# A change to a kernel

A Trainium2 kernel in raw Bass. Each change is traced through the code before it is run; then its result is given, and at the end why.

## The inputs

From the reference program:

~~~python
D_MODEL = 1024
BATCH = 1
SEQ = 256
DEPTH = 2
HEAD_DIM = 64
A_HEADS = D_MODEL // 256
B_HEADS = D_MODEL // 256
C_HEADS = D_MODEL // 128
A_WIDTH = A_HEADS * HEAD_DIM
B_WIDTH = B_HEADS * HEAD_DIM
C_WIDTH = C_HEADS * HEAD_DIM
D_MIX = A_WIDTH + B_WIDTH + C_WIDTH
CHUNK = 128
LN_EPS = 1e-5
RW_DECAY_LORA = 64
RW_A_LORA = 64
RW_GATE_LORA = 128
GN_EPS = 64e-5
C_KV_GROUPS = 2
C_Q_PER_GROUP = C_HEADS // C_KV_GROUPS
C_KV_WIDTH = C_KV_GROUPS * HEAD_DIM
CMP_BLOCK = 32
CMP_STRIDE = 16
CMP_HIDDEN = 2 * HEAD_DIM
SLC_BLOCK = 64
SLC_TOPK = 16
WINDOW = 512
Q_BLOCK = 128
NEG_INF = -1e30
FORCE = 1e4
ROPE_THETA = 500000.0
ROPE_DIM = HEAD_DIM // 4
D_FF = 2816
N_EXPERTS = 8
TOP_K = 2
PLE_DIM = 256
RMS_EPS = 1e-6
N_DENSE = (DEPTH + 1) // 2
N_MOE = DEPTH // 2
A_SIZES = (A_WIDTH, A_WIDTH)
B_SIZES = (B_WIDTH, B_WIDTH, B_WIDTH, RW_DECAY_LORA, RW_A_LORA, RW_GATE_LORA)
C_SIZES = (C_WIDTH,) + (C_KV_WIDTH,) * 6 + (3 * C_HEADS,)
A_COLS = 2 * A_WIDTH
N_MIXERS = 4
def setup_inputs(seed=0):
    out = dict(first_inputs(seed))
    for name, value in second_inputs(seed + 1).items():
        if name != "x":
            out[name + "_2"] = value
    return out
def setup_inputs(seed=0):
    import zlib
    import numpy as np
    out = dict(_drawn_inputs(seed))
    spreads = {}
    factors = {'router_b': 2.801,
     'ada_b_2': 3.617,
     'fox_fb_2': 28.376,
     'pool_scale_2': 3.31,
     'ret_gn_g_2': 3.85,
     'conv_b_2': 8.0,
     'conv_ln_g_2': 3.672,
     'conv_ln_b_2': 42.986}
    for name, (base, spread) in spreads.items():
        noise = np.random.default_rng([zlib.crc32(name.encode()), seed]).standard_normal(out[name].shape)
        drawn = base * np.exp(spread * noise) if base else spread * noise
        out[name] = __import__('jax').numpy.asarray(drawn.astype(out[name].dtype))
    for name, factor in factors.items():
        out[name] = (out[name] * factor).astype(out[name].dtype)
    return out
~~~

## The kernel

This version passes the check below. Parts that the changes do not touch are left out, as marked.

~~~python
import contextlib
import math
import numpy as np
import concourse.bass as bass
from concourse import mybir
from concourse.mybir import EngineType
F32 = mybir.dt.float32
I32 = mybir.dt.int32
ALU = mybir.AluOpType
ACT = mybir.ActivationFunctionType
AXX = mybir.AxisListType.X
WORKERS = (EngineType.PE, EngineType.Activation, EngineType.DVE)
P = 128
SEQ, D = 256, 1024
NT = SEQ // P
KD = D // P
HD = 64
FF = 2816
FB = FF // P
# ... lines 20 to 22 left out
NSLOT = 11
NWALK = 4
COLS = SLOT // KD
# ... lines 26 to 39 left out
class Queue:
# ... lines 41 to 44 left out
        self.count, self.met, self.before, self.key = {}, {}, None, f"start_{self.name}"
        self.ins, self.unsignalled = None, False
    def part(self, stage):
        self.close()
        self.key = f"{stage}_{self.name}"
# ... lines 50 to 54 left out
    def wait_ge(self, *signals):
        self.close()
        if not self.book.counting:
            for s in signals:
                self.until(*self.book.value[s])
# ... lines 60 to 62 left out
    def __call__(self, op, *args, **kw):
        self.close()
        if self.ordered and self.before is not None:
# ... lines 66 to 69 left out
    def then_inc(self, signal):
        assert self.unsignalled
        self.unsignalled = False
        n = self.count[self.key] = self.count.get(self.key, 0) + 1
        if not self.book.counting:
            self.ins.then_inc(self.book.sem(self.key), 1)
            assert signal is None or self.book.value[signal] == (self.key, n), signal
        elif signal is not None:
            assert signal not in self.book.value, signal
            self.book.value[signal] = (self.key, n)
        self.before = (self.key, n)
# ... lines 81 to 90 left out
        self.met, self.before = {}, None
# ... lines 92 to 106 left out
def spread(ap, axis, n):
    ap = ap.unsqueeze(axis)
    shape = list(ap.shape)
    shape[axis] = n
    return ap.to_broadcast(shape)
# ... lines 112 to 121 left out
    both, one, two = {}, {}, {}
# ... lines 123 to 159 left out
    both, one, two = const_arrays()
# ... lines 161 to 172 left out
def build(nc, d):
    V, S, T, G = nc.vector, nc.scalar, nc.tensor, nc.gpsimd
# ... lines 175 to 184 left out
    xt_flat = sb("transposed", KD * SEQ)
    xt = xt_flat.rearrange("p (k t) -> p k t", k=KD)
# ... lines 187 to 194 left out
    mods = sb("modulation", 2 * 48 + 16 + KD)
# ... lines 196 to 200 left out
    ps = nc.alloc_psum_tensor("ps", [P, 8, 512], F32)[:, :, :]
    cact, gains = mods[:, 112:112 + KD], mods[:, 96:112]
# ... lines 203 to 224 left out
    PLE_UP_SLOT, PLEG = 0, [1, 2, 3]
    FINAL_SLOT = 4
    SMALL2_SLOT, WIN2, WOUT2 = 3, [0, 1, 2, 0, 1, 2, 0], [1, 2, 0]
    def s1(name):
        at, n = small1[name]
        return slot(SMALL_SLOT)[:, at:at + n]
    def r1(name):
        at, n = rows1[name]
        return slot(ROWS_SLOT)[:, at:at + n]
    def s2(name):
        at, n = small2[name]
        return slot(SMALL2_SLOT)[:, at:at + n]
    def mm(out, stationary, moving, start=True, stop=True):
        return pe(T.matmul, out, stationary, moving, start=start, stop=stop)
    def turn(b, col, src):
        return pe(T.transpose, ps[:, b, col:col + P], src, C("ident"))
    def bank(b, **split):
        return ps[:, b, :].rearrange(f"p ({' '.join(split)} t) -> p {' '.join(split)} t", **split)
    HALVES, PLE_PARTS = ((0, 512), (512, 512)), ((0, COLS), (COLS, COLS), (2 * COLS, D - 2 * COLS))
    def act_squares(s, parts=HALVES, ready="{s}.h{i}{e}"):
        act.part("norm")
        act(S.activation, stat[:, 14:15], stat[:, 13:14], ACT.Sqrt)
        for i in range(NT):
            sums = stat[:, 16 + 4 * i:20 + 4 * i]
            for e, (at, n) in enumerate(parts):
                act.wait_ge(ready.format(s=s, i=i, e=e, n=2 * e + i))
                act(S.activation, xn[:, i, at:at + n], h[:, i, at:at + n], ACT.Square, scale=D ** -0.5,
                    accum_out=sums[:, e:e + 1])
                if e < len(parts) - 1:
                    act.then_inc(f"{s}.square{i}{e}")
            act.wait_ge(f"{s}.sum{i}")
            act(S.activation, stat[:, i:i + 1], sums[:, 0:1], ACT.Sqrt, bias=sums[:, len(parts) - 1:len(parts)]).then_inc(f"{s}.root{i}")
    def dve_sums(s, i, parts=HALVES):
        dve.part("norm")
        sums = stat[:, 16 + 4 * i:20 + 4 * i]
        dve.wait_ge(f"{s}.square{i}{len(parts) - 2}")
        if len(parts) == 3:
            dve(V.tensor_tensor, sums[:, 0:1], sums[:, 0:1], sums[:, 1:2], ALU.add)
        dve(V.tensor_scalar, sums[:, 0:1], sums[:, 0:1], 1e-6, None, ALU.add).then_inc(f"{s}.sum{i}")
    def dve_norm(s, parts=HALVES):
        for i in range(NT):
            dve_sums(s, i, parts)
            dve.wait_ge(f"{s}.root{i}")
            dve(V.reciprocal, stat[:, i:i + 1], stat[:, i:i + 1])
            dve(V.tensor_scalar, diag[:, i, :], C("ident"), stat[:, i:i + 1], None, ALU.mult).then_inc(f"{s}.diag{i}")
    def dve_natural(s):
        dve.part("norm")
        for i in range(NT):
            dve(V.tensor_scalar, xn[:, i, :], h[:, i, :], stat[:, i:i + 1], None, ALU.mult)
        dve.then_inc(f"{s}.natural")
    def pe_turn_h(s):
        pe.part("turn")
        for i in range(NT):
            pe.wait_ge(f"{s}.diag{i}")
            for q in range(2):
# ... lines 280 to 295 stand in the diff
            for q in range(2):
                act.wait_ge(f"{s}.turned{i}{q}")
                act(S.copy, xt[:, 4 * q:4 * q + 4, i * P:(i + 1) * P], bank(2 * i + q, k=4))
            act.then_inc(f"{s}.xt{i}")
    def pe_win(s, t, i, where, width):
        pe.part("win")
        n = min(COLS, width - t * COLS)
        w = slot(where[t])[:, 0:KD * n].rearrange("p (k n) -> p k n", k=KD)
# ... lines 304 to 310 stand in the diff
    def act_z(s, t, i, z, width):
        act.part("win")
        n = min(COLS, width - t * COLS)
        act.wait_ge(f"{s}.proj{t}{i}")
        act(S.copy, z[:, i, t * COLS:t * COLS + n], ps[:, (2 * t + i) % 2, 0:n]).then_inc(f"{s}.z{t}{i}")
    def pe_wout(s, turned, where):
        pe.part("wout")
        for c in range(3):
            w = slot(where[c])
            pe.wait_ge(f"{s}.wout{c}")
            for i in range(NT):
                if c == 0:
                    pe.wait_ge(f"{turned}.xt{i}")
                for q in range(2):
                    for k in range(3 * c, min(3 * c + 3, KD)):
                        mm(ps[:, 4 + 2 * i + q, :], xt[:, k, i * P:(i + 1) * P],
                           w[:, (k - 3 * c) * D + q * 512:(k - 3 * c) * D + (q + 1) * 512], k == 0, k == KD - 1)
                    if c == 2:
                        pe.then_inc(f"{s}.out{i}{q}")
            if c < 2:
                pe.then_inc(f"{s}.used{c}")
    def dve_add_residual(i, q, src):
        dve(V.tensor_tensor, h[:, i, q * 512:(q + 1) * 512], h[:, i, q * 512:(q + 1) * 512], src, ALU.add)
    def dve_gated_add(which, i, q, src):
        tmp = xn[:, i, q * 512:(q + 1) * 512]
        dve(V.tensor_tensor, tmp, src, gates2[:, which, q * 512:(q + 1) * 512], ALU.mult)
        dve_add_residual(i, q, tmp)
    def dve_head_norm(x, n, width, eps, tmp, st, s):
        s1_, s2_ = st[:, 0:n], st[:, 8:8 + n]
        dve(V.tensor_reduce, s1_, x, AXX, ALU.add)
        dve(V.tensor_scalar, s1_, s1_, 1.0 / width, None, ALU.mult)
        dve(V.tensor_tensor, x, x, spread(s1_, 2, width), ALU.subtract)
        dve(V.tensor_tensor, tmp, x, x, ALU.mult)
        dve(V.tensor_reduce, s2_, tmp, AXX, ALU.add)
        dve(V.tensor_scalar, s2_, s2_, 1.0 / width, eps, ALU.mult, ALU.add).then_inc(f"{s}.variance")
    def act_root(ap, n, s):
        act.wait_ge(f"{s}.variance")
        act(S.activation, ap[:, 0:n], ap[:, 0:n], ACT.Sqrt).then_inc(f"{s}.root")
    def dve_head_scale(x, n, width, st, s):
        s2_ = st[:, 8:8 + n]
        dve.wait_ge(f"{s}.root")
        dve(V.reciprocal, s2_, s2_)
        dve(V.tensor_tensor, x, x, spread(s2_, 2, width), ALU.mult)
    ROPE_WORK = [work[:, 20740 + 200 * e:20940 + 200 * e] for e in range(2)]
    def rope_buffers(e):
        w, n = Carve(ROPE_WORK[e]), (8, 32)[e]
        return w(NT), w(NT, n), w(NT, n), n
    def dve_rope_angles(e):
        posf, a, k, n = rope_buffers(e)
        dve.part("rope")
        dve(V.tensor_copy, posf, posi[:, NT * e:NT * e + NT])
        dve(V.tensor_tensor, a, spread(posf, 2, n), spread(C(("inv1", "inv2")[e]), 1, NT), ALU.mult)
        magic = 1.5 * 2 ** 23
        dve(V.tensor_scalar, k, a, 1.0 / (2 * math.pi), magic, ALU.mult, ALU.add)
        dve(V.tensor_scalar, k, k, magic, None, ALU.subtract)
# ... lines 366 to 377 left out
    def dve_rope_turn(e):
# ... lines 379 to 381 left out
        dve(V.tensor_scalar, k, k, -1.0, math.pi / 2, ALU.mult, ALU.add).then_inc(f"rope.turned{e}")
    def act_rope_cos(e):
        _, _, k, _ = rope_buffers(e)
        act.part("rope")
        act.wait_ge(f"rope.turned{e}")
# ... lines 387 to 411 left out
    def pe_weights_turn(pr, flat, g, b, s):
        for e, (m, st) in enumerate(flat[g:g + 4]):
            turn(b, e * P, pr[:, m, st * P:(st + 1) * P])
        pe.then_inc(f"{s}.weights{g // 4}")
    def act_weights_copy(pt, g, b, s):
        act.wait_ge(f"{s}.weights{g // 4}")
        act(S.copy, pt[:, g:g + 4, :], bank(b, a=4)).then_inc(f"{s}.pt{g // 4}")
# ... lines 419 to 504 left out
    def pe_at_turn_q(l, i, what):
# ... lines 506 to 509 left out
        for j in range(4):
            turn(6 + i, j * P, at_q[:, i, j * P:(j + 1) * P])
        pe.then_inc(f"at.{what}{l}{i}")
    def act_at_q(l, i, what):
# ... lines 514 to 516 left out
        act(S.mul, dst[:, i], bank(6 + i, j=4), HD ** -0.5).then_inc(f"at.{what}T{l}{i}")
# ... lines 518 to 528 left out
    def pe_at_turn_k(l):
        pe.part("at")
        pe.wait_ge(f"at.krotated{l}", f"at.rawT{l}1")
        for ty in range(2):
            for i in range(NT):
                turn(6, (2 * ty + i) * P, z1[:, i, ZC + 768 + 256 * ty:ZC + 896 + 256 * ty])
        pe.then_inc(f"at.k{l}")
    def act_at_k(l):
        act.part("at")
        act.wait_ge(f"at.k{l}")
        act(S.copy, at_kT, bank(6, a=2)).then_inc(f"at.kT{l}")
# ... lines 540 to 548 left out
    def pe_at_turn_pairs(l, i):
        pe.part("at")
        pe.wait_ge(f"at.pairs{l}", f"at.rotT{l}{i}")
        for a in range(4):
            turn(6 + i, a * P, at_dup[:, i, a].rearrange("p b d -> p (b d)"))
        pe.then_inc(f"at.turned{l}{i}")
    def act_at_pairs(l, i):
        act.part("at")
        act.wait_ge(f"at.turned{l}{i}")
        src = bank(6 + i, a=4)
# ... lines 559 to 634 left out
    def pe_at_cmp_turn(l):
        pe.part("at")
        pe.wait_ge(f"at.cw{l}")
        for e in range(4):
            turn(6, e * P, at_sc[:, 4 * e:4 * e + 4, :].rearrange("p m n -> p (m n)"))
        pe.then_inc(f"at.cturned{l}")
    def act_at_cmp_turn(l):
        act.part("at")
        act.wait_ge(f"at.cturned{l}")
        act(S.copy, at_pct, bank(6, a=4)).then_inc(f"at.pct{l}")
# ... lines 645 to 743 left out
    def pe_rw_turn_lo(l):
        pe.part("rw")
        pe.wait_ge(f"rw.lo{l}")
        for c in range(2):
            for i in range(NT):
                turn(2, (2 * c + i) * P, rw_lo[:, i, c * P:(c + 1) * P])
        pe.then_inc(f"rw.loturned{l}")
    def act_rw_lo_copy(l):
        act.part("rw")
        act.wait_ge(f"rw.loturned{l}")
        act(S.copy, rw_loT, bank(2, c=2)).then_inc(f"rw.loT{l}")
# ... lines 755 to 810 left out
    def act_rw_decays(l):
# ... lines 812 to 815 left out
        act(S.activation, rw_wn, cum, ACT.Exp, scale=-1.0)
# ... lines 817 to 830 left out
    def pe_rw_turn(l, e):
# ... lines 832 to 840 left out
        for pair in range(2):
            for i in range(NT):
                turn(b, (2 * pair + i) * P, src[:, i, pair * P:(pair + 1) * P])
        pe.then_inc(f"rw.turn{name}{l}")
    def act_rw_turn(l, e):
        act.part("rw")
        name, _, dst, b = RW_TURNS[e]
        act.wait_ge(f"rw.turn{name}{l}")
        act(S.copy, dst, bank(b, a=2, i=NT)).then_inc(f"rw.{name}T{l}")
# ... lines 850 to 873 left out
    def pe_rw_first(l):
        pe.part("rw")
        pe.wait_ge(f"rw.first{l}")
        for g in range(2):
            for e in range(4):
                turn(2 + g, e * P, rw_invT[:, 4 * g + e, :])
            pe.then_inc(f"rw.firstturn{l}{g}")
    def act_rw_first(l):
        act.part("rw")
        for g in range(2):
            act.wait_ge(f"rw.firstturn{l}{g}")
            act(S.copy, rw_inv[:, 4 * g:4 * g + 4, :], bank(2 + g, e=4)).then_inc(f"rw.inv{l}0{g}")
# ... lines 886 to 896 left out
    def act_rw_lx(l, n):
        act.part("rw")
        for g in range(2):
            act.wait_ge(f"rw.lx{l}{n}{g}")
            act(S.copy, rw_cx[:, 4 * g:4 * g + 4, :], bank(rw_banks(n)[0] + g, e=4)).then_inc(f"rw.cx{l}{n}{g}")
# ... lines 902 to 910 left out
    def dve_rw_inverse(l, n):
        dve.part("rw")
        for g in range(2):
            b = rw_banks(n)[1 - g]
            dve.wait_ge(f"rw.xlx{l}{n}{g}")
            for dst, at in ((rw_inv, b), (rw_invT, b + 1)):
                half = dst[:, 4 * g:4 * g + 4, :]
                dve(V.tensor_tensor, half, half, bank(at, e=4), ALU.subtract)
# ... lines 919 to 926 left out
    def dve_rw_hv(l):
        dve.part("rw")
        dve.wait_ge(f"rw.hv{l}")
        dve(V.tensor_copy, rw_n[:, :, 0:HD], bank(4, e=8))
# ... lines 931 to 940 left out
    def dve_rw_solve(l):
        dve.part("rw")
        for g in range(2):
            dve.wait_ge(f"rw.solved{l}{g}")
            dve(V.tensor_scalar, rw_u[:, 4 * g:4 * g + 4, :], bank(2 + g, e=4), -1.0, None, ALU.mult).then_inc(f"rw.u{l}{g}")
# ... lines 946 to 955 left out
    def dve_rw_inside(l):
        dve.part("rw")
        for g in range(2):
            src = bank(4 + g, e=4)
# ... lines 960 to 964 left out
    def pe_rw_turn_g(l):
        pe.part("rw")
        pe.wait_ge(f"rw.g{l}")
        for pair in range(2):
            for i in range(NT):
                turn(2, (2 * pair + i) * P, rw_gnat[:, i, pair * P:(pair + 1) * P])
        pe.then_inc(f"rw.gturned{l}")
    def act_rw_turn_g(l):
        act.part("rw")
        act.wait_ge(f"rw.gturned{l}")
        act(S.copy, rw_gT, bank(2, a=2)).then_inc(f"rw.gT{l}")
# ... lines 976 to 1052 left out
        dve(V.tensor_tensor, rw_gnat, rw_r, rw_k2, ALU.mult)
        dve(V.tensor_tensor, rw_gnat, rw_gnat, spread(r1("r_k"), 1, NT), ALU.mult)
        dve(V.tensor_reduce, rw_ss, per_head(rw_gnat), AXX, ALU.add)
        for i in range(NT):
            dve(V.tensor_tensor, rw_t2[:, i, :].rearrange("p (h d) -> p h d", h=4),
                rw_v[:, i, :].rearrange("p (h d) -> p h d", h=4), spread(rw_ss[:, 4 * i:4 * i + 4], 2, HD), ALU.mult)
    def dve_rw_finish(l):
        dve.part("rw")
        dve_head_scale(per_head(rw_y), 8, HD, rw_st, f"rw{l}")
        dve(V.tensor_tensor, rw_y, rw_y, spread(r1("gn_g"), 1, NT), ALU.mult)
        dve(V.tensor_tensor, rw_y, rw_y, spread(r1("gn_b"), 1, NT), ALU.add)
        dve(V.tensor_tensor, rw_y, rw_y, rw_t2, ALU.add)
        dve.wait_ge(f"rw.gg{l}")
        dve(V.tensor_tensor, xn[:, :, 256:512], rw_y, rw_gg, ALU.mult).then_inc(f"rw.out{l}")
    fw = Carve(zbuf)
    ff_silu, ff_hid = fw(2, SEQ), fw(2, SEQ)
    HALF_W = KD * COLS // 2
    ada_half = [[fw(HALF_W), fw(HALF_W)], [fw(HALF_W), xn_flat[:, 0:HALF_W]]]
    ada_sum = xn_flat[:, HALF_W:HALF_W + COLS]
    def pe_ff_up(s, j, turned):
        w = slot(j % NSLOT)
        pe.part("ff")
        pe.wait_ge(f"{s}.block{j}")
        if j > 1:
            pe.wait_ge(f"{s}.hid{j - 2}")
        for half in range(2):
            for k in range(KD):
                mm(ps[:, 2 * half + j % 2, 0:SEQ], w[:, half * D + k * P:half * D + (k + 1) * P], xt[:, k, :], k == 0, k == KD - 1)
        if turned is not None:
            pe.wait_ge(f"{s}.adasum{turned}")
            for g in range(3):
                mm(ps[:, 2 + j % 2, SEQ + g:SEQ + g + 1], ada_sum[:, g * P:(g + 1) * P], C("ones")[:, 0:1])
        pe.then_inc(f"{s}.up{j}")
    def act_ff_silu(s, j):
        act.part("ff")
        act.wait_ge(f"{s}.up{j}")
        if j > 1:
            act.wait_ge(f"{s}.hid{j - 2}")
        act(S.activation, ff_silu[:, j % 2, :], ps[:, j % 2, 0:SEQ], ACT.Silu).then_inc(f"{s}.silu{j}")
    def dve_ff_hid(s, j):
        dve.part("ff")
        dve.wait_ge(f"{s}.silu{j}")
        if j > 1:
            dve.wait_ge(f"{s}.down{j - 2}")
        dve(V.tensor_tensor, ff_hid[:, j % 2, :], ff_silu[:, j % 2, :], ps[:, 2 + j % 2, 0:SEQ], ALU.mult).then_inc(f"{s}.hid{j}")
    def pe_ff_down(s, j):
        w = slot(j % NSLOT)
        pe.part("ff")
        pe.wait_ge(f"{s}.hid{j}")
        for i in range(NT):
            for q in range(2):
                mm(ps[:, 4 + 2 * i + q, :], ff_hid[:, j % 2, i * P:(i + 1) * P], w[:, 2 * D + q * 512:2 * D + (q + 1) * 512],
                   j == 0, j == FB - 1)
                if j == FB - 1:
                    pe.then_inc(f"{s}.out{i}{q}")
# ... lines 1108 to 1114 stand in the diff
                n = j - 2
                if ada is not None and 0 <= n - 2 < ADA_TILES:
                    pe.wait_ge(f"{s}.mod{n - 2}")
                pe_ff_up(s, j + 1, n if ada is not None and 0 <= n < ADA_TILES else None)
            pe_ff_down(s, j)
    def act_ff(s, ada):
        act_ff_silu(s, 0)
        for j in range(FB):
            if j + 1 < FB:
                act_ff_silu(s, j + 1)
            if ada is not None and j < ADA_TILES:
# ... lines 1126 to 1132 stand in the diff
            act.load(ada_half[n % 2][part], d["ada"][ada][n][:, part * HALF_W:(part + 1) * HALF_W], f"ada{n % 2}", f"{s}.ada{n}")
    def dve_ada_sum(s, n):
        dve.part("ada")
        dve.wait_ge(f"{s}.ada{n}")
        if n:
            dve.wait_ge(f"{s}.up{n + 2}")
        for k in range(KD):
            row = ada_half[n % 2][k // 4].rearrange("p (k n) -> p k n", k=4)[:, k % 4, :]
            if k == 0:
                dve(V.tensor_scalar, ada_sum, row, cact[:, 0:1], None, ALU.mult)
            else:
                dve(V.scalar_tensor_tensor, out=ada_sum, in0=row, scalar=cact[:, k:k + 1], in1=ada_sum, op0=ALU.mult, op1=ALU.add)
        dve.then_inc(f"{s}.adasum{n}")
    def dve_ff(s, ada):
        dve_ff_hid(s, 0)
        for j in range(FB):
            if j + 1 < FB:
                dve_ff_hid(s, j + 1)
                n = j - 2
                if ada is not None and 0 <= n < ADA_TILES:
                    dve.part("ada")
                    dve(V.tensor_copy, mods[:, 48 * ada + 3 * n:48 * ada + 3 * n + 3],
                        ps[:, 2 + (j + 1) % 2, SEQ:SEQ + 3]).then_inc(f"{s}.mod{n}")
            if ada is not None and 1 <= j <= ADA_TILES:
                dve_ada_sum(s, j - 1)
    def sp_ff(s, tiles, first, slot_free):
        for j in range(FB):
            if j < NSLOT:
                sp.wait_ge(*slot_free[j])
            else:
                sp.wait_ge(f"{s}.down{j - NSLOT}")
            sp.load(slot(j % NSLOT), tiles[first + j], f"slot{j % NSLOT}", f"{s}.block{j}")
    lw = Carve(route_mem)
    ro_L, ro_ex, ro_sel, ro_pos, ro_gate = lw(NT, NE), lw(NT, NE), lw(NT, NE), lw(NE + 1, NT), lw(NE + 1, NT)
    ww = Carve(zbuf)
    ro_gt, ro_eq = ww(NE, NE), ww(NE, NE)
    ro_sm = stat[:, 48:48 + NT]
    def pe_route():
        pe.part("route")
        router = column(1, "router").rearrange("p (k e) -> p k e", k=KD)
        pe.wait_ge("ffn1.xt1", "ffn1.natural")
        for i in range(NT):
            for k in range(KD):
                mm(ps[:, 4, NE * i:NE * i + NE], xt[:, k, i * P:(i + 1) * P], router[:, k, :], k == 0, k == KD - 1)
        pe.then_inc("route.logits")
        pe.wait_ge("route.selected")
        mm(ps[:, 5, 0:NE], C("tri"), ro_sel[:, 0, :])
        mm(ps[:, 5, NE:2 * NE], C("tri"), ro_sel[:, 1, :], True, False)
        mm(ps[:, 5, NE:2 * NE], C("ones"), ro_sel[:, 0, :], False, True)
        mm(ps[:, 5, 2 * NE:3 * NE], C("ones"), ro_sel[:, 0, :], True, False)
        mm(ps[:, 5, 2 * NE:3 * NE], C("ones"), ro_sel[:, 1, :], False, True)
        pe.then_inc("route.counts")
    def dve_route():
        dve.part("route")
        dve.wait_ge("route.logits")
# ... lines 1188 to 1192 left out
            dve(V.tensor_tensor, ro_eq, ro_eq, C("before").rearrange("p (e j) -> p e j", e=NE), ALU.mult)
# ... lines 1194 to 1224 left out
    mo_xg, mo_y = fw(KD, P), fw(D)
# ... lines 1226 to 1240 left out
    def pe_mo_gather(e):
# ... lines 1242 to 1245 left out
        for k in range(KD):
# ... lines 1247 to 1249 left out
    def dve_mo_xg(e):
        dve.part("mo")
        dve.wait_ge(f"mo.gathered{e}")
        for q in range(2):
            dve(V.tensor_tensor, mo_xg[:, 4 * q:4 * q + 4, :], bank(4 + q, k=4),
                spread(column(1, "g_ffn")[:, 4 * q:4 * q + 4], 2, P), ALU.mult)
        dve.then_inc(f"mo.xg{e}")
    def pe_mo_up(n):
# ... lines 1258 to 1267 left out
        for half in range(2):
            for k in range(KD):
                mm(ps[:, j % 2, half * P:(half + 1) * P], w[:, half * D + k * P:half * D + (k + 1) * P], mo_xg[:, k, :], k == 0, k == KD - 1)
# ... lines 1271 to 1304 left out
    def pe_mo_pick_turn(e):
# ... lines 1306 to 1309 left out
        for i in range(NT):
            turn(6, i * P, mo_pickg[:, i, :])
# ... lines 1312 to 1376 left out
    def dve_spread_gates():
# ... lines 1378 to 1380 left out
        for n in range(4):
            i, e0 = divmod(n, 2)
            V.wait_ge(book.sem("all_spread"), n + 1)
            V.tensor_copy(al_gate[:, 4 * e0:4 * e0 + 4, i * P:(i + 1) * P], bank(n, e=4)).then_inc(book.sem("all_gate"), 1)
        V.wait_ge(book.sem("all_gate"), 4)
    def pe_all_up(turn, j):
        w = slot(j)
        landed, n = book.value[f"moe.block{j}"]
        T.wait_ge(book.sem(landed), turn * 16 + n)
        if j > 1:
            T.wait_ge(book.sem("all_hid"), turn * NSLOT + j - 1)
        for half in range(2):
            for k in range(KD):
                t = T.matmul(ps[:, 2 * half + j % 2, 0:SEQ], w[:, half * D + k * P:half * D + (k + 1) * P], xt[:, k, :],
                             start=k == 0, stop=k == KD - 1)
        t.then_inc(book.sem("all_up"), 1)
    def pe_all_down(turn, j):
        w = slot(j)
        T.wait_ge(book.sem("all_hid"), turn * NSLOT + j + 1)
# ... lines 1400 to 1404 left out
    def act_all_silu(turn, j):
        S.wait_ge(book.sem("all_up"), turn * NSLOT + j + 1)
        if j > 1:
            S.wait_ge(book.sem("all_hid"), turn * NSLOT + j - 1)
        S.activation(al_silu[:, j % 2, :], ps[:, j % 2, 0:SEQ], ACT.Silu).then_inc(book.sem("all_silu"), 1)
    def dve_all_hid(turn, e, j):
        V.wait_ge(book.sem("all_silu"), turn * NSLOT + j + 1)
        V.tensor_tensor(al_silu[:, j % 2, :], al_silu[:, j % 2, :], al_gate[:, e, :], ALU.mult).then_inc(book.sem("all_weighted"), 1)
        V.wait_ge(book.sem("all_weighted"), turn * NSLOT + j + 1)
        if j > 1:
            V.wait_ge(book.sem("moe_freed"), turn * NSLOT + j - 1)
        V.tensor_tensor(al_hid[:, j % 2, :], al_silu[:, j % 2, :], ps[:, 2 + j % 2, 0:SEQ], ALU.mult).then_inc(book.sem("all_hid"), 1)
    def everywhere():
        pe_spread_gates()
        dve_spread_gates()
        with nc.Fori(0, NE, engines=WORKERS) as e, nc.Fori(0, FB // NSLOT, engines=WORKERS) as c:
            turn = e * (FB // NSLOT) + c
            pe_all_up(turn, 0)
            for j in range(NSLOT):
                if j + 1 < NSLOT:
                    pe_all_up(turn, j + 1)
                pe_all_down(turn, j)
                act_all_silu(turn, j)
                dve_all_hid(turn, e, j)
# ... lines 1429 to 1438 left out
    pl_pT = slot(PLE_UP_SLOT)[:, 2 * D:2 * D + 2 * SEQ].rearrange("p (k t) -> p k t", k=2)
    def ple_columns(n):
        c, i = divmod(n, 2)
        return c, i, c * COLS, min(COLS, D - c * COLS)
    def pe_ple(l):
        s = f"ple{l}"
        pe.part("ple")
        pe.wait_ge(f"{s}.up_w")
        for n in range(6):
            c, i, at, width = ple_columns(n)
            w = slot(PLEG[c])[:, 0:KD * width].rearrange("p (k n) -> p k n", k=KD)
            if i == 0:
                pe.wait_ge(f"{s}.gate_w{c}")
            if c == 0:
                pe.wait_ge(f"{s}.xt{i}")
            if n > 1:
                pe.wait_ge(f"{s}.mul{n - 2}")
            for k in range(KD):
                mm(ps[:, 4 + n % 2, 0:width], xt[:, k, i * P:(i + 1) * P], w[:, k, :], k == 0, k == KD - 1)
            pe.then_inc(f"{s}.gate{n}")
            for k in range(2):
                mm(ps[:, 6 + n % 2, 0:width], pl_pT[:, k, i * P:(i + 1) * P], slot(PLE_UP_SLOT)[:, k * D + at:k * D + at + width],
                   k == 0, k == 1)
            pe.then_inc(f"{s}.up{n}")
    def act_ple(l):
        s = f"ple{l}"
        act.part("ple")
        for n in range(6):
            _, i, _, width = ple_columns(n)
            act.wait_ge(f"{s}.gate{n}")
            if n > 1:
                act.wait_ge(f"{s}.add{n - 2}")
            act(S.activation, pl_sg[:, i, 0:width], ps[:, 4 + n % 2, 0:width], ACT.Sigmoid).then_inc(f"{s}.sig{n}")
    def dve_ple(l):
        s = f"ple{l}"
        dve.part("ple")
        for n in range(6):
            _, i, at, width = ple_columns(n)
            dve.wait_ge(f"{s}.sig{n}", f"{s}.up{n}")
            dve(V.tensor_tensor, pl_sg[:, i, 0:width], pl_sg[:, i, 0:width], ps[:, 6 + n % 2, 0:width], ALU.mult).then_inc(f"{s}.mul{n}")
            dve(V.tensor_tensor, h[:, i, at:at + width], h[:, i, at:at + width], pl_sg[:, i, 0:width], ALU.add).then_inc(f"{s}.add{n}")
    def sp_ple(l, free):
        s = f"ple{l}"
        sp.wait_ge(*free[PLE_UP_SLOT])
        sp.load(slot(PLE_UP_SLOT)[:, 0:2 * D + 2 * SEQ], d["ple_proj"][l], f"slot{PLE_UP_SLOT}", f"{s}.up_w")
        for c in range(3):
            n = KD * min(COLS, D - c * COLS)
            sp.wait_ge(*free[PLEG[c]])
            sp.load(slot(PLEG[c])[:, 0:n], d["ple_gate"][l, c, :, 0:n], f"slot{PLEG[c]}", f"{s}.gate_w{c}")
    ad_rep = Carve(work, 16000)(16, P)
    def dve_adapt(l):
        dve.part("adapt")
        mod = mods[:, 48 * l:48 * l + 48]
        dve.wait_ge(f"small2{l}")
        dve(V.tensor_tensor, mod, mod, s2("ada_b"), ALU.add)
# ... lines 1494 to 1500 stand in the diff
        for g, at in enumerate((16, 40)):
            dve(V.tensor_copy, ad_rep[:, 8 * g:8 * g + 8, :], spread(mod[:, at:at + 8], 2, P))
        dve.then_inc(f"adapt{l}.rep")
    def pe_adapt(l):
        pe.part("adapt")
        pe.wait_ge(f"adapt{l}.rep")
        for q in range(4):
            for e in range(4):
                mm(ps[:, 4 + q, e * P:(e + 1) * P], ad_rep[:, 4 * q + e, :], C("ident"))
            pe.then_inc(f"adapt{l}.spread{q}")
    def act_adapt(l):
        act.part("adapt")
        for q in range(4):
            act.wait_ge(f"adapt{l}.spread{q}")
            act(S.copy, gates_flat[:, 512 * q:512 * q + 512], ps[:, 4 + q, :])
        act.then_inc(f"adapt{l}.gates")
    w_ = Carve(work[:, 0:2800])
    cf_gl, cf_padded, cf_acc, cf_y, cf_t1 = w_(NT, 256), w_(2, CONVW - 1 + SEQ), w_(2, SEQ), w_(NT, 256), w_(NT, 256)
    def act_cf_gate(l):
        act.part("cf")
        act.wait_ge(f"mixb{l}.z11")
        act(S.activation, cf_gl, z2[:, :, 256:512], ACT.Sigmoid).then_inc(f"cf.gate{l}")
    def dve_cf_gate(l):
        dve.part("cf")
        dve.wait_ge(f"cf.gate{l}")
        dve(V.tensor_tensor, cf_gl, cf_gl, z2[:, :, 0:256], ALU.mult).then_inc(f"cf.gl{l}")
        dve(V.memset, cf_padded[:, :, 0:CONVW - 1], 0.0).then_inc(f"cf.pad{l}")
    def pe_cf_turn(l):
        pe.part("cf")
        pe.wait_ge(f"cf.gl{l}")
        for a in range(2):
            for i in range(NT):
                turn(2, (2 * a + i) * P, cf_gl[:, i, a * P:(a + 1) * P])
        pe.then_inc(f"cf.turned{l}")
    def act_cf_turn(l):
        act.part("cf")
        act.wait_ge(f"cf.turned{l}", f"cf.pad{l}")
        act(S.copy, cf_padded[:, :, CONVW - 1:], bank(2, a=2)).then_inc(f"cf.padded{l}")
    def dve_cf_conv(l, j0, j1):
        dve.part("cf")
        dve.wait_ge(f"cf.padded{l}")
        cw = s2("conv_w").rearrange("p (a j) -> p a j", a=2)
        for j in range(j0, j1):
            for a in range(2):
                if j == 0:
                    dve(V.tensor_scalar, cf_acc[:, a, :], cf_padded[:, a, 0:SEQ], cw[:, a, 0:1], s2("conv_b")[:, a:a + 1],
                        ALU.mult, ALU.add)
                else:
                    dve(V.scalar_tensor_tensor, out=cf_acc[:, a, :], in0=cf_padded[:, a, j:j + SEQ], scalar=cw[:, a, j:j + 1],
                        in1=cf_acc[:, a, :], op0=ALU.mult, op1=ALU.add)
        if j1 == CONVW:
            dve.then_inc(f"cf.conv{l}")
    def pe_cf_back(l):
        pe.part("cf")
        pe.wait_ge(f"cf.conv{l}")
        for i in range(NT):
            for a in range(2):
                turn(2, (2 * i + a) * P, cf_acc[:, a, i * P:(i + 1) * P])
        pe.then_inc(f"cf.back{l}")
    def dve_cf_norm(l):
        dve.part("cf")
        dve.wait_ge(f"cf.back{l}")
        dve(V.tensor_copy, cf_y, bank(2, i=2)).then_inc(f"cf.y{l}")
# ... lines 1564 to 1567 left out
    def dve_cf_scale(l):
        dve.part("cf")
        dve_head_scale(cf_y, NT, 256, stats(2), f"cf{l}")
        dve(V.tensor_tensor, cf_y, cf_y, spread(s2("ln_g"), 1, NT), ALU.mult)
        dve(V.tensor_tensor, cf_y, cf_y, spread(s2("ln_b"), 1, NT), ALU.add).then_inc(f"cf.normed{l}")
# ... lines 1573 to 1580 left out
    def pe_fx_turn(l, which):
        pe.part("fx")
        pe.wait_ge(f"mixb{l}.z21", f"adapt{l}.gates")
        for pair in range(2):
            for i in range(NT):
                at = 512 + 256 * which + pair * P
                turn(3 + which, (2 * pair + i) * P, z2[:, i, at:at + P])
        pe.then_inc(f"fx.turned{l}{which}")
    def act_fx_turn(l, which):
        act.part("fx")
        act.wait_ge(f"fx.turned{l}{which}")
        src = bank(3 + which, a=2, i=NT)
# ... lines 1593 to 1596 left out
    def dve_fx_logit(l):
        dve.part("fx")
        dve.wait_ge(f"mixb{l}.z31")
        dve(V.tensor_tensor, fx_lf, z2[:, :, 1280:1284], spread(s2("fb"), 1, NT), ALU.add)
        dve(V.tensor_scalar, fx_cq, fx_lf, -1.0, None, ALU.mult)
        dve(V.tensor_tensor, fx_e1, fx_lf, fx_cq, ALU.max).then_inc(f"fx.abs{l}")
    def act_fx_exp(l):
        act.part("fx")
        act.wait_ge(f"fx.abs{l}")
        act(S.activation, fx_e1, fx_e1, ACT.Exp, scale=-1.0).then_inc(f"fx.exp{l}")
# ... lines 1607 to 1635 left out
    def dve_fx_sums(l):
# ... lines 1637 to 1639 left out
        for pair in range(2):
            dve.wait_ge(f"fx.sums{l}{pair}")
            dve(V.tensor_copy, fx_ck[:, 2 * pair:2 * pair + 2, :], bank(4 - pair, a=2)).then_inc(f"fx.ck{l}{pair}")
# ... lines 1643 to 1690 left out
    def pe_po_pool(l):
        pe.part("po")
        band = C("band").rearrange("p (g n) -> p g n", g=4)
        pe.wait_ge(f"mixb{l}.z41", f"adapt{l}.gates", "const2")
# ... lines 1695 to 1701 left out
    def act_po(l):
        act.part("po")
        act.wait_ge(f"po.pooled{l}")
        act(S.copy, po_dT, bank(5, a=2)).then_inc(f"po.dT{l}")
    def pe_po_mix(l):
        pe.part("po")
        pw = s2("pool_w").rearrange("p (a d) -> p a d", a=2)
# ... lines 1709 to 1715 left out
    def dve_po(l):
        dve.part("po")
        dve.wait_ge(f"po.mixed{l}")
        for par in range(2):
            for i in range(NT):
                dve(V.tensor_tensor, xn[:, i, 256:512].rearrange("p (a b d) -> p a b d", a=2, b=2)[:, :, par, :],
                    ps[:, (5, 2)[par], i * P:(i + 1) * P].rearrange("p (a d) -> p a d", a=2),
                    s2("pool_scale").rearrange("p (a b d) -> p a b d", a=2, b=2)[:, :, par, :], ALU.mult)
# ... lines 1724 to 1728 left out
    def dve_re_rotate(l, which):
        dve.part("re")
        dve.wait_ge(f"mixb{l}.z51", "rope.ready1")
        at = 1540 + 256 * which
        dve_rotate(heads(re_qk[:, which], 4), heads(z2[:, :, at:at + 256], 4), 4, 32, cos2, sin2, re_tmp).then_inc(f"re.rotated{l}{which}")
    def pe_re_turn(l, which):
        pe.part("re")
        pe.wait_ge(f"re.rotated{l}{which}", f"adapt{l}.gates")
        for pair in range(2):
            for i in range(NT):
                turn(6 + which, (2 * pair + i) * P, re_qk[:, which, i, pair * P:(pair + 1) * P])
        pe.then_inc(f"re.turned{l}{which}")
    def act_re_turn(l, which):
        act.part("re")
        act.wait_ge(f"re.turned{l}{which}")
        act(S.copy, (re_qT, re_kT)[which], bank(6 + which, a=2)).then_inc(f"re.T{l}{which}")
# ... lines 1745 to 1759 left out
    def pe_re_values(l):
        pe.part("re")
        pe.wait_ge(f"re.masked{l}3", f"mixb{l}.z61")
# ... lines 1763 to 1768 left out
    def dve_re_norm(l):
        dve.part("re")
        dve.wait_ge(f"re.values{l}")
        dve(V.tensor_copy, re_o, bank(6, i=2))
        dve_head_norm(per_head(re_o), 8, HD, 1e-6, per_head(re_t1), stats(1), f"re{l}")
    def act_re_gate(l):
        act.part("re")
        act.wait_ge(f"mixb{l}.z61", f"re.rotated{l}1")
# ... lines 1777 to 1780 left out
    def dve_re_out(l):
        dve.part("re")
        dve_head_scale(per_head(re_o), 8, HD, stats(1), f"re{l}")
        dve(V.tensor_tensor, re_o, re_o, spread(s2("gn_g"), 1, NT), ALU.mult)
        dve.wait_ge(f"re.gate{l}")
        dve(V.tensor_tensor, xn[:, :, 512:768], re_o, re_gate, ALU.mult).then_inc(f"re.out{l}")
    def pe_turn_mixed(s, outs):
        pe.part("turn")
        pe.wait_ge(*outs)
        for i in range(NT):
            for q in range(2):
                for k in range(4):
                    turn(2 * i + q, k * P, xn[:, i, (4 * q + k) * P:(4 * q + k + 1) * P])
                pe.then_inc(f"{s}.turned{i}{q}")
# ... lines 1795 to 1798 left out
    def dve_residual(s, after, which=None):
        dve.part("residual")
        for i in range(NT):
            for q in range(2):
                dve.wait_ge(f"{s}.out{i}{q}")
                if which is None:
# ... lines 1805 to 1969 left out
    def dve_mixers1(l):
# ... lines 1971 to 1976 left out
        dve_scale_xt(s, column(l, "g_mix"))
# ... lines 1978 to 2046 left out
        dve_scale_xt(f"ffn{l}", column(l, "g_ffn"))
        if l == 1:
            dve_natural("ffn1")
    def sp_mixers1(l, free):
        s = f"mix{l}"
        def win(t):
            n = KD * min(COLS, DIN1 - t * COLS)
# ... lines 2054 to 2069 left out
            sp.wait_ge(f"{s}.proj{t - 2}1")
            win(t)
        for tag, where, t in (("kc", KC_SLOT, 6), ("vc", VC_SLOT, 7)):
            sp.wait_ge(f"{s}.proj{t}1")
            sp.load(slot(where)[:, 0:2048], d[f"{tag}_w1"][l], f"slot{where}", f"{tag}{l}")
        for c, freed in enumerate((f"at.kc{l}", f"at.vc{l}", f"{s}.used0")):
            sp.wait_ge(freed)
            sp.load(slot(WOUT1[c]), d["w_out"][l, c], f"slot{WOUT1[c]}", f"{s}.wout{c}")
    def slots_after_mixers1(l):
        done = (*outs1(l), "rope.ready1")
        return [(f"mix{l}.out11",), (f"mix{l}.used1",), (f"rw.out{l}",), (*outs1(l), f"at.blocks{l}")] + [done] * 7
    def pe_mixers2(l):
        s = f"mixb{l}"
        def win(t, i):
            pe_win(s, t, i, WIN2, DIN2)
        pe_turn_h(s)
        win(0, 0)
        win(0, 1)
        win(1, 0)
        win(1, 1)
        pe_adapt(l)
        win(2, 0)
        pe_cf_turn(l)
        win(2, 1)
        win(3, 0)
        pe_fx_turn(l, 0)
        pe_fx_turn(l, 1)
        win(3, 1)
        win(4, 0)
        win(4, 1)
        pe_po_pool(l)
        win(5, 0)
        pe_fx_sums(l)
        pe_cf_back(l)
        win(5, 1)
        pe_fx_scores(l, 0, 0)
        pe_fx_scores(l, 0, 1)
        pe_po_mix(l)
        win(6, 0)
        pe_fx_weights(l, 0)
        win(6, 1)
        pe_re_turn(l, 0)
        pe_re_turn(l, 1)
        pe_fx_values(l, 0)
        for hh in range(4):
            pe_re_scores(l, hh)
        pe_fx_scores(l, 1, 0)
        pe_fx_scores(l, 1, 1)
        pe_re_values(l)
        pe_fx_weights(l, 1)
        pe_fx_values(l, 1)
        pe_turn_mixed(f"outb{l}", outs2(l))
        pe_wout(s, f"outb{l}", WOUT2)
        pe_turn_h(f"ffnb{l}")
    def act_mixers2(l):
# ... lines 2125 to 2131 stand in the diff
        act_adapt(l)
        act_cf_gate(l)
        z(2, 0)
        act_cf_turn(l)
        z(2, 1)
        z(3, 0)
        act_fx_turn(l, 0)
        act_fx_turn(l, 1)
        z(3, 1)
        act_fx_exp(l)
        act_fx_log(l)
        z(4, 0)
        z(4, 1)
        act_po(l)
        z(5, 0)
        z(5, 1)
        act_cf_root(l)
        act_fx_softmax(l, 0)
        z(6, 0)
        act_fx_weights(l, 0)
        z(6, 1)
        act_re_turn(l, 0)
        act_re_turn(l, 1)
        act_cf_out(l)
        act_re_gate(l)
        act_fx_softmax(l, 1)
        act_fx_weights(l, 1)
# ... lines 2159 to 2170 stand in the diff
        dve_fx_logit(l)
        dve_fx_plus(l)
        dve_fx_forget(l)
        dve_cf_conv(l, 24, CONVW)
        dve_fx_sums(l)
        dve_cf_norm(l)
        dve_fx_mask(l, 0)
        dve_cf_scale(l)
        dve_po(l)
        dve_fx_sum(l, 0)
        dve_re_rotate(l, 0)
        dve_re_rotate(l, 1)
        dve_fx_out(l, 0)
        for hh in range(4):
            dve_re_mask(l, hh)
        dve_fx_mask(l, 1)
        dve_re_norm(l)
        dve_fx_sum(l, 1)
        dve_fx_out(l, 1)
# ... lines 2190 to 2196 stand in the diff
            n = KD * min(COLS, DIN2 - t * COLS)
            sp.load(slot(WIN2[t])[:, 0:n], d["w_in2"][l, t, :, 0:n], f"slot{WIN2[t]}", f"{s}.win{t}")
        n_rows = d["rows2"].shape[1]
        sp.wait_ge(*free[SMALL2_SLOT])
        sp.load(slot(SMALL2_SLOT)[:, 0:n_small2], d["small2"][l], f"slot{SMALL2_SLOT}", f"small2{l}.columns")
        sp.load(slot(SMALL2_SLOT)[:, n_small2:n_small2 + n_rows], d["rows2"][l:l + 1].to_broadcast([P, n_rows]),
                f"slot{SMALL2_SLOT}", f"small2{l}")
        for t in range(3):
            sp.wait_ge(*free[t])
            win(t)
        for t in range(3, TILES2):
            sp.wait_ge(f"{s}.proj{t - 3}1")
            win(t)
        for c, t in enumerate((4, 5, 6)):
            sp.wait_ge(f"{s}.proj{t}1")
            sp.load(slot(WOUT2[c]), d["w_out2"][l, c], f"slot{WOUT2[c]}", f"{s}.wout{c}")
    def slots_after_mixers2(l):
        return [(f"mixb{l}.out11",), (f"mixb{l}.used0",), (f"mixb{l}.used1",)] + [outs2(l)] * 8
    def dve_final(s, parts, out, signal):
        dve.wait_ge(f"{s}.gain")
        for i in range(NT):
            dve_sums(s, i, parts)
            dve.part("final")
            dve.wait_ge(f"{s}.root{i}")
            dve(V.reciprocal, stat[:, i:i + 1], stat[:, i:i + 1])
            for q in range(2):
                at = slice(q * 512, (q + 1) * 512)
                dve(V.scalar_tensor_tensor, out=out[:, i, at], in0=h[:, i, at], scalar=stat[:, i:i + 1],
                    in1=slot(FINAL_SLOT)[:, at], op0=ALU.mult, op1=ALU.mult).then_inc(f"{signal}{i}{q}")
    def sp_final(s, n, free):
        sp.wait_ge(free)
        sp.load(slot(FINAL_SLOT)[:, 0:D], d["g_final"][n:n + 1].to_broadcast([P, D]), f"slot{FINAL_SLOT}", f"{s}.gain")
    def sp_program():
        sp.load(h, d["x"], "x", "x")
        sp.load(cols.rearrange("p l n -> p (l n)"), d["cols"].rearrange("p l n -> p (l n)"), "cols", "cols")
        sp_mixers1(0, [()] * 4)
        sp_ff("ffn0", d["ffn"], 0, slots_after_mixers1(0))
        after = [(f"ffn0.down{NSLOT + n}",) for n in range(NSLOT - 1)] + [("ffn0.out11",)]
        sp_ple(0, after)
        sp_mixers1(1, [("ple0.up5",), ("ple0.gate1",), ("ple0.gate3",), ("ple0.gate5",)])
        sp.wait_ge(*outs1(1))
        sp.load(cst[:, shared_width:width2], d["const2"], "const", "const2")
        sp_moe()
        after = [(f"mo.down{NE * FB - NSLOT + n}",) for n in range(NSLOT)]
        sp_ple(1, after)
        sp_final("final1", 0, after[FINAL_SLOT][0])
        sp_mixers2(0, [("ple1.up5",), ("ple1.gate1",), ("ple1.gate3",), ("ple1.gate5",)])
        sp_ff("ffnb0", d["ffn2"], 0, slots_after_mixers2(0))
        after = [(f"ffnb0.down{NSLOT + n}",) for n in range(NSLOT - 1)] + [("ffnb0.out11",)]
        sp_mixers2(1, after)
        sp_ff("ffnb1", d["ffn2"], FB, slots_after_mixers2(1))
        sp_final("final2", 1, f"ffnb1.down{NSLOT + FINAL_SLOT}")
        for i in range(NT):
            sp.wait_ge(f"final2.out{i}1")
            sp.load(d["out"][:, i, :], xn[:, i, :], "out", "stored")
# ... lines 2252 to 2261 left out
    def pe_second():
# ... lines 2263 to 2265 left out
        for l in range(2):
            pe_mixers2(l)
            pe_ff(f"ffnb{l}", 1 if l == 0 else None)
# ... lines 2269 to 2277 left out
    def act_second():
# ... lines 2279 to 2282 left out
        for l in range(2):
            act_mixers2(l)
            act_ff(f"ffnb{l}", 1 if l == 0 else None)
        act_squares("final2")
    def dve_first():
# ... lines 2288 to 2293 left out
        dve_scale_xt("ple0", column(0, "g_ple"))
# ... lines 2295 to 2298 left out
    def dve_second():
        dve.wait_ge("moe.done")
        dve_norm("ple1")
        dve_scale_xt("ple1", column(1, "g_ple"))
        dve_ple(1)
        dve_final("final1", PLE_PARTS, h, "mixb0.h")
        for l in range(2):
            dve_mixers2(l)
            dve_ff(f"ffnb{l}", 1 if l == 0 else None)
            dve_residual(f"ffnb{l}", "mixb1" if l == 0 else "final2", 1)
# ... lines 2309 to 2343 left out
def column_tiles(w, cols=COLS):
    L, _, n = w.shape
    t = -(-n // cols)
    out = np.zeros((L, t, P, KD * cols), np.float32)
    for c in range(t):
        m = min(cols, n - c * cols)
        out[:, c, :, 0:KD * m] = w[:, :, c * cols:c * cols + m].reshape(L, KD, P, m).transpose(0, 2, 1, 3).reshape(L, P, KD * m)
    return out
def row_tiles(w):
    L = w.shape[0]
    out = np.zeros((L, 3, P, 3, D), np.float32)
    blocks = w.reshape(L, KD, P, D)
    for k in range(KD):
        out[:, k // 3, :, k % 3] = blocks[:, k]
    return out.reshape(L, 3, P, 3 * D)
def ffn_tiles(w1, w3, w2):
    E = w1.shape[0]
    out = np.empty((E, FB, P, 3, D), np.float32)
    for e, w in enumerate((w1, w3)):
        out[:, :, :, e] = w.reshape(E, KD, P, FB, P).transpose(0, 3, 2, 1, 4).reshape(E, FB, P, D)
# ... lines 2364 to 2371 left out
def lay_out(a):
    both, one, two = const_arrays()
# ... lines 2374 to 2385 left out
    router = a["router_w"].reshape(1, KD, P, NE).transpose(0, 2, 1, 3).reshape(1, P, KD * NE)
# ... lines 2387 to 2438 left out
~~~

## The check

Each version is built for the chip and then run in the instruction-level simulator with its race detector on. The run must end, and the outputs must be finite and agree with the reference within bounds. A version can fail by a data race, a semaphore race, a deadlock, NaN or inf, wrong values, a read of memory that it has not written, or a refusal by the build. The simulator fills memory that was never written with NaN and refuses most reads of bytes that still belong to an earlier tile.

## Change 1, to the kernel above

~~~diff
--- before.py
+++ after.py
@@ -280,16 +280,33 @@
                 for k in range(4):
                     mm(ps[:, 2 * i + q, k * P:(k + 1) * P], h[:, i, (4 * q + k) * P:(4 * q + k + 1) * P], diag[:, i, :])
                 pe.then_inc(f"{s}.turned{i}{q}")
-    def dve_scale_xt(s, mult, add=None):
+    def dve_scale_xt(s, mult):
         dve.part("turn")
         for i in range(NT):
             for q in range(2):
-                out = xt[:, 4 * q:4 * q + 4, i * P:(i + 1) * P]
                 dve.wait_ge(f"{s}.turned{i}{q}")
-                dve(V.tensor_tensor, out, bank(2 * i + q, k=4), spread(mult[:, 4 * q:4 * q + 4], 2, P), ALU.mult)
-                if add is not None:
-                    dve(V.tensor_tensor, out, out, spread(add[:, 4 * q:4 * q + 4], 2, P), ALU.add)
+                dve(V.tensor_tensor, xt[:, 4 * q:4 * q + 4, i * P:(i + 1) * P], bank(2 * i + q, k=4),
+                    spread(mult[:, 4 * q:4 * q + 4], 2, P), ALU.mult)
             dve.then_inc(f"{s}.xt{i}")
+    def dve_modulate_xt(s, mult, add):
+        dve.part("turn")
+        for i in range(NT):
+            dve.wait_ge(f"{s}.turned{i}0")
+            for n in range(4):
+                dve(V.tensor_scalar, xt[:, n, i * P:(i + 1) * P], ps[:, 2 * i, n * P:(n + 1) * P], mult[:, n:n + 1],
+                    add[:, n:n + 1], ALU.mult, ALU.add)
+            dve.then_inc(f"{s}.xt{i}")
+    def act_modulate_xt(s, mult, add):
+        act.part("turn")
+        act.wait_ge(f"{s}.modulation")
+        for i in range(NT):
+            act.wait_ge(f"{s}.turned{i}1")
+            for n in range(4, KD):
+                act(S.activation, xt[:, n, i * P:(i + 1) * P], ps[:, 2 * i + 1, (n - 4) * P:(n - 3) * P], ACT.Identity,
+                    bias=add[:, n:n + 1], scale=mult[:, n:n + 1])
+            act.then_inc(f"{s}.xta{i}")
+    def xt_ready(s, i):
+        return (f"{s}.xt{i}", f"{s}.xta{i}") if s[:4] in ("mixb", "ffnb") else (f"{s}.xt{i}",)
     def act_copy_xt(s):
         act.part("turn")
         for i in range(NT):
@@ -304,7 +321,10 @@
         b = (2 * t + i) % 2
         if i == 0:
             pe.wait_ge(f"{s}.win{t}")
-        pe.wait_ge(f"{s}.z{t - 1}{i}" if t else f"{s}.xt{i}")
+        if t:
+            pe.wait_ge(f"{s}.z{t - 1}{i}")
+        else:
+            pe.wait_ge(*xt_ready(s, i))
         for k in range(KD):
             mm(ps[:, b, 0:n], xt[:, k, i * P:(i + 1) * P], w[:, k, :], k == 0, k == KD - 1)
         pe.then_inc(f"{s}.proj{t}{i}")
@@ -1108,7 +1128,7 @@
         if j < FB - 1:
             pe.then_inc(f"{s}.down{j}")
     def pe_ff(s, ada):
-        pe.wait_ge(f"{s}.xt1")
+        pe.wait_ge(*xt_ready(s, 1))
         pe_ff_up(s, 0, None)
         for j in range(FB):
             if j + 1 < FB:
@@ -1126,7 +1146,7 @@
                 act_ada_load(s, ada, j)
     def act_ada_load(s, ada, n):
         if n == 0:
-            act.wait_ge(f"{s}.xt1")
+            act.wait_ge(*xt_ready(s, 1))
         if n > 1:
             act.wait_ge(f"{s}.adasum{n - 2}")
         for part in range(2):
@@ -1494,7 +1514,7 @@
         for e, (at, name) in enumerate(((8, "g_mix"), (32, "g_ffn"))):
             o = gains[:, 8 * e:8 * e + 8]
             dve(V.tensor_scalar, o, mod[:, at:at + 8], 1.0, None, ALU.add)
-            dve(V.tensor_tensor, o, o, s2(name), ALU.mult)
+            dve(V.tensor_tensor, o, o, s2(name), ALU.mult).then_inc(f"{('mixb', 'ffnb')[e]}{l}.modulation")
     def dve_adapt_gates(l):
         dve.part("adapt")
         mod = mods[:, 48 * l:48 * l + 48]
@@ -2125,7 +2145,9 @@
         s = f"mixb{l}"
         def z(t, i):
             act_z(s, t, i, z2, DIN2)
+        mod = mods[:, 48 * l:48 * l + 48]
         act_squares(s)
+        act_modulate_xt(s, gains[:, 0:8], mod[:, 0:8])
         for t in range(2):
             z(t, 0)
             z(t, 1)
@@ -2159,12 +2181,13 @@
         act_re_root(l)
         act_copy_xt(f"outb{l}")
         act_squares(f"ffnb{l}")
+        act_modulate_xt(f"ffnb{l}", gains[:, 8:16], mod[:, 24:32])
     def dve_mixers2(l):
         s = f"mixb{l}"
         mod = mods[:, 48 * l:48 * l + 48]
         dve_adapt(l)
         dve_norm(s)
-        dve_scale_xt(s, gains[:, 0:8], mod[:, 0:8])
+        dve_modulate_xt(s, gains[:, 0:8], mod[:, 0:8])
         dve_adapt_gates(l)
         dve_cf_gate(l)
         dve_cf_conv(l, 0, 24)
@@ -2190,7 +2213,7 @@
         dve_re_out(l)
         dve_residual(s, f"ffnb{l}", 0)
         dve_norm(f"ffnb{l}")
-        dve_scale_xt(f"ffnb{l}", gains[:, 8:16], mod[:, 24:32])
+        dve_modulate_xt(f"ffnb{l}", gains[:, 8:16], mod[:, 24:32])
     def sp_mixers2(l, free):
         s = f"mixb{l}"
         def win(t):
~~~

### Trace

1. The hunks in order.
- H1: `dve_scale_xt` loses `add`. New `dve_modulate_xt` (VectorE, banks `2*i`, `xt` blocks 0..3, signal `xt{i}`), `act_modulate_xt` (ScalarE, banks `2*i+1`, blocks 4..7, signal `xta{i}`, waits `modulation`), and `xt_ready`.
- H2: `pe_win` at t=0 waits `xt_ready(s, i)`.
- H3: `pe_ff` waits `xt_ready(s, 1)`.
- H4: `act_ada_load` at n=0 waits `xt_ready(s, 1)`.
- H5: `dve_adapt` signals `mixb{l}.modulation` (e=0) and `ffnb{l}.modulation` (e=1).
- H6, H7: `act_mixers2` calls `act_modulate_xt` after each `act_squares`.
- H7, H8: `dve_mixers2` calls `dve_modulate_xt`.

2. Indices. `pe_turn_h` writes `ps[:, 2*i+q, k*P:(k+1)*P]` from `h` block `4*q+k`. VectorE, i=0: bank 0, n=0..3, columns 0:128 to 384:512, into `xt[:, 0..3, 0:128]`. At i=1 it reads bank 2 into columns 128:256. ScalarE, i=0: bank 1, n=4 reads 0:128, n=7 reads 384:512. At i=1 it reads bank 3. Block n of the old `bank(2*i+q, k=4)` met `mult[:, 4q+k]`, the same column n. All 8 blocks by 2 halves are written, once each. The old result was `x*mult + add`. `tensor_scalar` with mult then add gives it, and the Trainium skill, "ScalarE: Activation LUTs", states that an ACTIVATE computes func(scale*in+bias), with both allowed as per-partition pointers. Only rounding differs.

3. Operands. The `tensor_scalar` has one PSUM input and two fp32 pointer scalars cut from `mods`, so they share a dtype, and all start at partition 0. The activation reads PSUM, writes SBUF and takes `[128,1]` fp32 scale and bias. That page lists identity among the functions present in every table set. No memory is added. The remaining `dve_scale_xt` calls printed pass two arguments.

4. Signals and keys. `key = f"{stage}_{self.name}"`: `turn` on ScalarE already exists through `act_copy_xt`, `adapt` on VectorE through `dve_adapt`, so no new semaphore. Each key is incremented by one engine, and `book.value` is recounted. Names `mixb0/1.modulation`, `ffnb0/1.modulation` and `xta{i}` each occur once, as the assert in `then_inc` demands. `"mixb0"[:4]` is `mixb`. `"mix0"`, `"ffn0"`, `"ffn1"` give one-element tuples with the old name.

5. Same-engine order. `__call__` holds `if self.ordered and self.before is not None:`. Its body and the setting of `ordered` are left out. The printed chains, such as `dve_head_norm`, read the previous result with no explicit wait, and the Trainium skill, "VectorE: DVE Perf Modes", says such a read needs a semaphore. A passing kernel therefore has that branch waiting on `before` for VectorE. On ScalarE the last `Sqrt` in `act_squares` reads as bias the `accum_out` of the `Square` just before it, with no printed wait, which shows the same. The trailing `then_inc` after four instructions thus covers all four.

6. Who writes `gains` and `mod` before ScalarE reads them? `dve_adapt` does `mod += ada_b` first, then `gains[:, 0:8]` (e=0, signal `mixb{l}.modulation`), then `gains[:, 8:16]` (signal `ffnb{l}.modulation`). Both signals follow the `mod` add in the VectorE chain. `act.wait_ge(f"{s}.modulation")` closes the read for `mod[:, 0:8]` and `mod[:, 24:32]`. `dve_adapt_gates` only reads `mod`.

7. Overwrite of `gains` at l=1 against ScalarE reads at l=0? `dve_adapt(1)` follows `dve_ff("ffnb0")`, which waits `ffnb0.silu{j}`. Those come from ScalarE after both l=0 modulations, and also behind `pe_ff`'s wait on `ffnb0.xta1`. The `mods[:, 48:96]` copies in `dve_ff` touch columns that l=0 does not read. This hazard is ordered.

8. PSUM banks. VectorE reads 0 and 2, ScalarE 1 and 3: never one bank for both. Can TensorE write a bank still being read? `win(0,0)` writes bank 0 after `xt0`, `xta0`. `win(0,1)` writes bank 1, read by ScalarE at i=0. It waits `xta1`, and the earlier `xta0` wait also stands. Banks 2 and 3 are next written by `pe_cf_turn` and `pe_fx_turn`, behind `win(0,1)`'s wait on `xt1` and `xta1`. For `ffnb`, `pe_ff_up(s, 0)` writes banks 0 and 2, j=1 writes 1 and 3, all behind `xt1`, `xta1`. ScalarE reading bank 1 while TensorE fills bank 2 is a different bank.

9. Write-after-read on `xt`, now from ScalarE. For `ffnb{l}` the last reader is `pe_wout`. `act.wait_ge(turned{i}1)` is met by `pe_turn_h` matmuls issued later, and the Trainium skill, "TensorE: Matmul & The Clock Gate", states that matmuls complete in program order. For `mixb1` the readers are the `pe_ff_up` matmuls of `ffnb0`, and for `mixb0` those of `pe_ple(1)`, both earlier on TensorE. The previous writer `act_copy_xt` is earlier on ScalarE. For `mixb0` it is `dve_scale_xt("ple1")`, which `pe_ple` waited for, and for `mixb1` it is the `ffnb0` modulation, which `pe_ff` waited for. The two engines write disjoint blocks.

10. What did `xt{i}` imply before? It covered `turned{i}1`. Now `xt{i}` covers only `turned{i}0`, so VectorE may run on while TensorE reads `h` block 4..7 and `diag[:, 1]`. Next VectorE writes: `ad_rep` (in `work`), then `cf_gl` and the memset of `cf_padded` behind `cf.gate`, which follows `z11`. The next `h` write is `dve_residual`, behind `out{i}{q}`. The next `diag` write is behind that. After `ffnb`, `dve_ff_hid` waits `silu0`. None that touches `h` or `diag` can overtake the turn. The other printed waits on `xt` names are `outb`, `ple`, `ffn1`, all unchanged.

11. `act_ada_load` n=0 writes `zbuf` and, at n=1, `xn_flat`. It waits `ffnb0.xt1` and its own engine's `xta1`, signalled earlier in program order, so the wait is satisfiable. Together they imply at least what the old `xt1` did.

12. Deadlock? ScalarE: `act_squares(s)` signals `root0`, `root1`, then waits `modulation`, `turned01`, `turned11`. VectorE: `dve_adapt` needs only `small2{l}`, whose load waits `ple1.gate5` or an `ffnb0.down`, both earlier. `dve_norm` needs the roots and gives `diag0`, `diag1`. TensorE: `pe_turn_h` needs the diags, then `win(0,0)` needs `xta0`, which comes before `z(0,0)` on ScalarE. For `ffnb`, `act_squares` precedes the modulation, `pe_turn_h` ends `pe_mixers2`, and `act_ff` follows. No cycle forms.

13. Weighing. No fault is found. The riskiest new access is ScalarE's read of bank 1 and bank 3 beside TensorE's reuse of them, closed by `pe.wait_ge(*xt_ready(s, i))` in `pe_win` and `xt_ready(s, 1)` in `pe_ff`. The residual doubt is the unprinted body of `Queue` and unprinted waiters on `xt`. The version should pass.

Verdict before the run: it passes the check (chance of passing: 88 in 100).

### Result

The version passed the check. It also gave the right result on a Trainium2 chip.

## Why change 1 passed

A near version failed with a data race:

~~~text
PsumBankConflict: PSUM bank conflict (core 0): DVE READ(ps) and the earlier Activation READ(ps) both use PSUM bank 0, partitions 0-31, and nothing orders them: the earlier instruction is Activation instruction #507 and engine DVE is only synchronized with Activation instructions through #506.
Prior Instruction I-13315 : ACT Activation wait:S[norm_act]>=60 out=[dt.float32@transposed_set+512:[[2048, 128], [1, 128]]] in=[dt.float32@ps_set+256:[[4096, 128], [1, 128]], dt.float32@modulation_set+2:[[120, 128], [1, 1]], dt.float32@modulation_set+98:[[120, 128], [1, 1]], 0] func=ActivationFunctionType.Identity  update:S[turn_act]++1
[cut]
~~~

From that version to this one:

~~~diff
--- before.py
+++ after.py
@@ -292,10 +292,8 @@
         dve.part("turn")
         for i in range(NT):
-            for q in range(2):
-                dve.wait_ge(f"{s}.turned{i}{q}")
-                for k in range(2):
-                    n = 4 * q + k
-                    dve(V.tensor_scalar, xt[:, n, i * P:(i + 1) * P], ps[:, 2 * i + q, k * P:(k + 1) * P], mult[:, n:n + 1],
-                        add[:, n:n + 1], ALU.mult, ALU.add)
+            dve.wait_ge(f"{s}.turned{i}0")
+            for n in range(4):
+                dve(V.tensor_scalar, xt[:, n, i * P:(i + 1) * P], ps[:, 2 * i, n * P:(n + 1) * P], mult[:, n:n + 1],
+                    add[:, n:n + 1], ALU.mult, ALU.add)
             dve.then_inc(f"{s}.xt{i}")
     def act_modulate_xt(s, mult, add):
@@ -303,10 +301,8 @@
         act.wait_ge(f"{s}.modulation")
         for i in range(NT):
-            for q in range(2):
-                act.wait_ge(f"{s}.turned{i}{q}")
-                for k in range(2, 4):
-                    n = 4 * q + k
-                    act(S.activation, xt[:, n, i * P:(i + 1) * P], ps[:, 2 * i + q, k * P:(k + 1) * P], ACT.Identity,
-                        bias=add[:, n:n + 1], scale=mult[:, n:n + 1])
+            act.wait_ge(f"{s}.turned{i}1")
+            for n in range(4, KD):
+                act(S.activation, xt[:, n, i * P:(i + 1) * P], ps[:, 2 * i + 1, (n - 4) * P:(n - 3) * P], ACT.Identity,
+                    bias=add[:, n:n + 1], scale=mult[:, n:n + 1])
             act.then_inc(f"{s}.xta{i}")
     def xt_ready(s, i):
~~~

The change puts two engines, VectorE and ScalarE, on the output of `pe_turn_h` at the same time, so the most likely place to break was the PSUM banks. The deciding rule comes from the Trainium skill, "PSUM — Partial Sum Buffer": two different engines on one bank × quadrant collide, read against read included, even at disjoint columns.

This version splits the work by bank. `dve_modulate_xt` reads `ps[:, 2 * i, n * P:(n + 1) * P]`, banks 0 and 2. `act_modulate_xt` reads `ps[:, 2 * i + 1, (n - 4) * P:(n - 3) * P]`, banks 1 and 3.

The near version split by columns. Both engines read `ps[:, 2 * i + q, ...]`, VectorE with `range(2)` and ScalarE with `range(2, 4)`. Both waited on the same `turned{i}{q}`, and neither waited for the other. The message names such a pair in bank 0. I-13315 is an `Identity` activation reading `ps_set+256` (k=2), with bias `modulation_set+2`, scale `modulation_set+98` (`gains` at 96, plus 2) and output `transposed_set+512` (block 2 × 256): i=0, q=0 of `mixb0`. The later DVE read is cut from the message, but the code fixes it. DVE is synchronized with ScalarE through #506, the instruction before I-13315, which is the `Sqrt` that signals `root1`. Between that wait in `dve_norm` and the wait on `cf.gate`, the only VectorE reads of `ps` are those of `dve_modulate_xt`. Message and skill page agree. The near version on a chip: not run.

TensorE's reuse of these banks is held back by `pe.wait_ge(*xt_ready(s, i))` and `xt_ready(s, 1)`.

The trace in hindsight. Step 8 decided it: VectorE on banks 0 and 2, ScalarE on 1 and 3, which is the split that the near version lacked. Step 13 ranked TensorE's reuse of banks 1 and 3 as riskier; the near run points to the reader-against-reader pair instead. Step 5 inferred the body of `Queue.__call__` from passing chains, since those lines are left out. Steps 10 and 13 could not cover unprinted waiters on `xt`. The pass with the race detector settles both doubts for the check, and the chip run gave the right result.

To carry over. When a PSUM evacuation is split between ScalarE and VectorE and neither waits for the other, check that each engine reads its own banks (or quadrants), because disjoint columns of one bank still collide. Then check that each later reader of the result waits for each engine that wrote what it reads, and each later writer of a bank for the engine that read it, directly or through a signal that follows that engine's.
